# A change to a kernel

A Trainium2 kernel in raw Bass. Each change is traced through the code before it is run; then its result is given, and at the end why.

## The inputs

From the reference program:

~~~python
D_MODEL = 1024
BATCH = 1
SEQ = 512
DEPTH = 1
HEAD_DIM = 128
DN_HEADS = D_MODEL // 256
DN_WIDTH = DN_HEADS * HEAD_DIM
CONV_WIDTH = 4
CHUNK = 64
SWA_GROUPS = ((128, 1), (512, 4), (2048, 16))
N_GROUPS = 3
SWA_HEADS = D_MODEL // 256
SWA_WIDTH = SWA_HEADS * HEAD_DIM
ROPE_DIM = HEAD_DIM // 4
ROPE_THETA = 500000.0
N_BRANCHES = 2
EPS = 1e-6
NEG_INF = -1e30
IN_SIZES = (3 * DN_WIDTH, DN_WIDTH, DN_HEADS, DN_HEADS,
            N_GROUPS * SWA_WIDTH, N_GROUPS * SWA_WIDTH, N_GROUPS * SWA_WIDTH, SWA_WIDTH,
            N_BRANCHES * D_MODEL)
IN_COLS = sum(IN_SIZES)
DEPTH_2 = 2
N_MEM = 256
GRID_W = 64
Q_BLOCK = 128
NEG_INF_2 = -1e30
D_FF = 2816
MLA_HEADS = 8
MLA_Q_LORA = 256
MLA_KV_LORA = 128
MLA_NOPE = 64
MLA_ROPE = 32
MLA_QK = MLA_NOPE + MLA_ROPE
MLA_V = 64
ROPE_THETA_2 = 10000.0
SWA_HEADS_2 = 4
SWA_KV_HEADS = 2
SWA_GROUP = SWA_HEADS_2 // SWA_KV_HEADS
SWA_DH = 64
SWA_WINDOW = 128
NA_HEADS = 4
NA_DH = 64
NA_KR = 8
NA_KC = 16
MEM_HEADS = 4
def setup_inputs(seed=0):
    out = dict(first_inputs(seed))
    for name, value in second_inputs(seed + 1).items():
        if name != "x":
            out[name + "_2"] = value
    return out
def setup_inputs(seed=0):
    import zlib
    import numpy as np
    out = dict(_drawn_inputs(seed))
    spreads = {}
    factors = {'norm_w': 3.901,
     'dn_dt_bias': 8.0,
     'dn_norm_w': 5.719,
     'q_norm_w': 8.0,
     'k_norm_w': 8.0,
     'ffn1_norm_2': 4.515,
     'mla_q_norm_2': 6.844,
     'mla_kv_norm_2': 3.129,
     'mla_q_gain_2': 6.515,
     'mla_k_gain_2': 6.236,
     'swa_q_gain_2': 8.0,
     'swa_k_gain_2': 8.0,
     'swa_sink_2': 6.525,
     'na_q_gain_2': 8.0,
     'na_k_gain_2': 8.0,
     'mem_norm_x_2': 8.0,
     'mem_norm_m_2': 8.0,
     'mem_q_gain_2': 8.0,
     'mem_k_gain_2': 8.0,
     'ffn2_norm_2': 7.004}
    for name, (base, spread) in spreads.items():
        noise = np.random.default_rng([zlib.crc32(name.encode()), seed]).standard_normal(out[name].shape)
        drawn = base * np.exp(spread * noise) if base else spread * noise
        out[name] = __import__('jax').numpy.asarray(drawn.astype(out[name].dtype))
    for name, factor in factors.items():
        out[name] = (out[name] * factor).astype(out[name].dtype)
    return out
~~~

## The kernel

This version passes the check below. Parts that the changes do not touch are left out, as marked.

~~~python
# ... lines 1 to 3 stand in the diff
from concourse import mybir
F32 = mybir.dt.float32
F32R = mybir.dt.float32r
ALU = mybir.AluOpType
ACT = mybir.ActivationFunctionType
AX = mybir.AxisListType
P = 128
T = 512
TT = T // P
D = 1024
KT = D // P
EPS = 1e-6
NEG = -1e30
LOWEST = -3.0e38
RING = 4
SLOT = 11 * P
HD = 128
NH = 4
CONV = 4
CHUNK = 64
WINDOWS = ((128, 1), (512, 4), (2048, 16))
NG = 3
# ... lines 26 to 30 left out
GRID_W = 64
MLA_HEADS, NOPE, ROPE2, MLA_V = 8, 64, 32, 64
QK2 = NOPE + ROPE2
DH = 64
SWA_WINDOW = 128
NA_KR, NA_KC = 8, 16
GRP = ((0, 512), (512, 256), (768, 256))
class Tally:
    def __init__(self, credit):
        self.credit, self.count, self.turn, self.per = credit, {}, None, {}
# ... lines 41 to 46 left out
    def ready(self, s, k=1):
        self.count.setdefault((s.name, "ready"), self.credit.get(s.name, 0))
        return self._next((s.name, "ready"), k)
    def passed(self, s, value):
        self.count[(s.name, "ready")] = value
    def free(self, s, k=1):
        return self._next((s.name, "free"), k)
    @contextmanager
    def loop(self, engine, n, ready=(), free=()):
        per = {(s.name, "ready"): k for s, k in ready} | {(s.name, "free"): k for s, k in free}
        for s, _ in ready:
            self.count.setdefault((s.name, "ready"), self.credit.get(s.name, 0))
        before = {k: self.count.get(k, 0) for k in per}
        with engine.Fori(0, n) as turn:
            self.turn, self.per = turn, per
            yield turn
            self.turn, self.per = None, {}
        for k, moved in per.items():
            assert self.count.get(k, 0) - before[k] == moved, (k, self.count.get(k, 0) - before[k], moved)
            self.count[k] = before[k] + n * moved
class Scope:
    def __init__(self, nc, ctx, part, credit):
        self.nc, self.ctx, self.part, self.credit, self.sems = nc, ctx, part, credit, {}
    def sb(self, name, *shape, dtype=F32, ctx=None):
        ctx = self.ctx if ctx is None else ctx
        return ctx.enter_context(self.nc.sbuf_tensor(f"{self.part}_{name}", [P, *shape], dtype))
# ... lines 73 to 78 left out
def psum_banks(nc, ctx):
    return [ctx.enter_context(nc.psum_tensor(f"bank{i}", [P, 512], F32)) for i in range(8)]
GRID_C = 16
# ... lines 82 to 88 left out
    def __init__(self, nc, sc, banks, xT, ones, own_h=True, slot=SLOT):
        self.nc, self.banks, self.xT, self.ones = nc, banks, xT, ones
# ... lines 91 to 94 left out
            self.h_hi = sc.sb("h_hi", KT, T, dtype=F32R)
        self.sq = sc.sb("squares", 2, T)
        self.rstd = sc.sb("rstd", T)
        self.w_full = [sc.sem(f"w_full{i}") for i in range(RING)]
        self.strip_done = sc.sem("strip_done", RING)
# ... lines 100 to 110 left out
        self.x_done = sc.sem("x_done", 2)
# ... lines 112 to 114 left out
    slot = at % RING
    e.wait_ge(sh.strip_done, seen.free(sh.strip_done))
    width = src.shape[-1]
# ... lines 118 to 120 left out
    slot = at % RING
    e.wait_ge(sh.w_full[slot], seen.ready(sh.w_full[slot], 16))
    return sh.ring[:, slot, :]
def norm_pool(e, seen, sh, src, width=T, wait_x=True, first=False, also=None):
# ... lines 125 to 136 left out
        sq = sh.tile_sq[:, k % 2, 0:width]
# ... lines 138 to 142 left out
def norm_pe(e, seen, sh, width=T):
# ... lines 144 to 158 left out
def norm_act(e, seen, sh, width=T, rstd=None):
# ... lines 160 to 166 left out
def norm_dve(e, seen, sh, src, out, gain, done, width=T, tiles=KT):
# ... lines 168 to 206 left out
        self.h_hi, self.h_lo = sc.sb("h_hi", KT, T, dtype=F32R), sc.sb("h_lo", KT, T, dtype=F32R)
# ... lines 208 to 241 left out
def halves_mm(e, out, hv, at, i, hi, lo, start, stop):
    cols = slice(i * P, (i + 1) * P)
    return three_mm(e, out, hv.high(at)[:, cols], hv.low(at)[:, cols], hi, lo, start, stop)
def halves_here(e, seen, sh, hv, at, mixed=False):
# ... lines 246 to 257 left out
def ffn_pe(e, seen, sh, hv, at, more_norm=None):
    h0 = seen.ready(sh.h_done, KT) - KT
    def turn(first):
        for j in range(2):
            e.wait_ge(sh.act_done, seen.free(sh.act_done))
            for part in range(2):
                s = at + 2 * j + part
                e.wait_ge(hv.w_lo_done, seen.ready(hv.w_lo_done))
                seen.ready(sh.w_full[s % RING], 16)
                for k in range(KT):
                    if first and j == 0 and part == 0:
                        e.wait_ge(sh.h_done, h0 + k + 1)
                    mm = halves_mm(e, sh.banks[2 * j + part][:, :], hv, s, k, hv.h_hi[:, k, :],
                                   hv.h_lo[:, k, :], k == 0, k == KT - 1)
                mm.then_inc(sh.strip_done, 1)
                if first and j == 1 and part == 0:
                    norm_pe(e, seen, sh)
                    if more_norm is not None:
                        more_norm()
# ... lines 277 to 301 left out
def h_high_act(e, sh, gain, done, hi, k, x_written=None):
# ... lines 303 to 305 left out
def h_low_dve(e, seen, sh, hv, gain, k, hi=None, lo=None):
# ... lines 307 to 311 left out
def ffn_act(e, seen, sh, hv, at, next_width=None, next_gain=None, x_before=2, norm=None, next_square=None):
# ... lines 313 to 319 left out
    def tile(f, j, width, split=True):
# ... lines 321 to 355 left out
def ffn_dve(e, seen, sh, hv, at, next_width=None, next_gain=None, norm=None, residual=None):
# ... lines 357 to 362 left out
    def tile(f, j, width, split=True):
# ... lines 364 to 391 left out
    for n in range(KT):
        width = W_OUT if n < KT - 1 else next_width
# ... lines 394 to 399 left out
        e.scalar_tensor_tensor(out=x, in0=sh.banks[4 + n % 2][:, :], scalar=0.5, in1=x,
                               op0=ALU.mult, op1=ALU.add).then_inc(sh.x_done, 1)
# ... lines 402 to 405 left out
class Jobs:
    def __init__(self, sc, sq=None, tmp=None, sum_banks=(2, 3)):
        self.sum_banks = sum_banks
        self.g = sc.sb("gained", 2, T)
        self.sq = sc.sb("job_squares", 2, T) if sq is None else sq
        self.rs = sc.sb("job_rstd", 2, T)
# ... lines 412 to 415 left out
        self.lned = sc.sem("job_lned")
# ... lines 417 to 426 stand in the diff
                e.wait_ge(jb.gained, seen.free(jb.gained))
                if "needs" in job:
                    e.wait_ge(*job["needs"])
                for i, part in enumerate(job["parts"]):
                    if job.get("halves"):
                        at = halves_here(e, seen, sh, hv, at, mixed)
                        for m, (off, (hi, lo)) in enumerate(part):
                            mm = halves_mm(e, banks[j % 2][:, 0:job["width"]], hv, at - 1, off // P, hi, lo,
                                           i == 0 and m == 0, i == len(job["parts"]) - 1 and m == len(part) - 1)
                        mm.then_inc(sh.strip_done, 1)
                        continue
                    w = strip_here(e, seen, sh, at)
                    at += 1
                    for m, (off, rhs) in enumerate(part):
                        mm = e.matmul(banks[j % 2][r0:r0 + rn, 0:job["width"]], w[:, off:off + rn], rhs,
                                      start=(i == 0 and m == 0),
                                      stop=(i == len(job["parts"]) - 1 and m == len(part) - 1))
                    mm.then_inc(sh.strip_done, 1)
            if turn == "finish" and j > 0:
                job, b = jobs[j - 1], (j - 1) % 2
# ... lines 447 to 463 stand in the diff
                w = job["width"]
                e.wait_ge(sh.strip_done, seen.ready(sh.strip_done, len(job["parts"])))
                e.wait_ge(jb.summed, seen.free(jb.summed))
                src = sh.banks[j % 2][r0:r0 + rn, 0:w]
                if "by" in job:
                    e.wait_ge(jb.gained, job["number"])
                    src = jb.g[r0:r0 + rn, j % 2, 0:w]
                e.activation(jb.sq[r0:r0 + rn, j % 2, 0:w], src, ACT.Square).then_inc(jb.squared, 1)
                if hv is not None and job.get("split", True):
                    split_strip_act(e, seen, sh, hv, at + j + 2, KT * P)
            if turn == "finish" and j > 0:
                job, b = jobs[j - 1], (j - 1) % 2
# ... lines 476 to 482 stand in the diff
        yield
# ... lines 484 to 492 stand in the diff
                w = job["width"]
# ... lines 494 to 498 left out
                e.wait_ge(jb.done, seen.free(jb.done))
# ... lines 500 to 542 left out
def jobs_dve(e, seen, sh, jb, jobs, hv=None, at=0):
    for _ in jobs_dve_steps(e, seen, sh, jb, jobs, hv, at):
        pass
def jobs_loop(sh, jb, at, jobs, hv=None):
    n = len(jobs)
    strips = sum(len(j["parts"]) for j in jobs)
    own = sum(j.get("rope") == "own" for j in jobs)
    blocks = sum(j.get("rope") == "blocks" for j in jobs)
    slots = {}
    for i in range(strips):
        slots[(at + i) % RING] = slots.get((at + i) % RING, 0) + 16
    pe_r = [(sh.w_full[s], k) for s, k in slots.items()] + [(jb.squared, n)]
    pe_f = [(jb.gained, n), (jb.rstd, n)]
    act_r = [(sh.strip_done, strips), (jb.summed, n), (jb.lned, n)]
    act_f = [(jb.summed, n), (jb.done, n)]
    dve_r = [(jb.squared, n), (jb.gained, n), (jb.rstd, n)]
    if own or blocks:
        dve_r.append((jb.roped, 3 * own + 4 * blocks))
    if hv is not None:
        act_r += [(s, 16 * strips // RING) for s in sh.w_full]
        dve_r.append((hv.w_hi_done, strips))
        pe_r = [(hv.w_lo_done, strips)] + pe_r[len(slots):]
    return pe_r, pe_f, act_r, act_f, dve_r, [(jb.done, n)], strips
class Attn:
    def __init__(self, sc, keys, s_banks, t_banks, o_banks, big, slots=8):
        self.sb_, self.tb, self.ob = s_banks, t_banks, o_banks
        self.keys = keys
        self.sc, self.p, self.pt = big
        self.nm = sc.sb("neg_max", slots)
        self.mx = sc.sb("row_max", slots)
        self.sums = sc.sb("row_sums", slots)
        self.es = sc.sb("sink_exp", slots)
        self.rec = sc.sb("row_recip", slots)
        self.scored = sc.sem("at_scored")
        self.biased = sc.sem("at_biased", len(s_banks))
        self.maxed = sc.sem("at_maxed")
        self.exped = sc.sem("at_exped", 2)
        self.turned = sc.sem("at_turned")
        self.pt_done = sc.sem("at_pt_done", len(t_banks))
        self.pv_done = sc.sem("at_pv_done", 2)
        self.sunk = sc.sem("at_sunk")
        self.recip = sc.sem("at_recip")
        self.o_done = sc.sem("at_o_done", len(o_banks))
def chunks(unit):
    n = len(unit["vs"])
    return [range(c, min(c + 4, n)) for c in range(0, n, 4)]
def attn_pe_steps(e, seen, sh, at_, units, ident):
    seg = [0]
# ... lines 591 to 596 stand in the diff
            b = at_.sb_[seg[0] % len(at_.sb_)]
            free = at_.exped if bias is None else at_.biased
# ... lines 599 to 606 stand in the diff
            b = at_.tb[chunk[0] % len(at_.tb)]
            e.wait_ge(at_.pt_done, seen.free(at_.pt_done))
            for i, kt in enumerate(ch):
                mm = e.transpose(banks[b][:, i * P:(i + 1) * P], at_.p[:, u % 2, kt * P:(kt + 1) * P],
# ... lines 611 to 616 stand in the diff
        e.wait_ge(at_.pt_done, seen.ready(at_.pt_done, len(chunks(unit))))
        if unit["first"]:
            e.wait_ge(at_.o_done, seen.free(at_.o_done))
        vs = unit["vs"]
        for i, v in enumerate(vs):
            mm = e.matmul(banks[at_.ob[ob]][:, c0:c0 + unit["dv"]], at_.pt[:, u % 2, i * P:(i + 1) * P], v,
                          start=(i == 0), stop=(i == len(vs) - 1))
        mm.then_inc(at_.pv_done, 1)
# ... lines 625 to 639 stand in the diff
            yield
    values(n - 1)
    yield
def attn_pe(e, seen, sh, at_, units, ident):
    for _ in attn_pe_steps(e, seen, sh, at_, units, ident):
        pass
def attn_act_steps(e, seen, sh, at_, units):
    banks = sh.banks
    seg = [0]
    chunk = [0]
    def exps(u):
        unit = units[u]
        nk = sum(s[2] for s in unit["segs"])
        e.wait_ge(at_.maxed, seen.ready(at_.maxed))
        src = at_.sc[:, u % 2, 0:nk] if unit["segs"][0][3] is not None else \
            banks[at_.sb_[seg[0] % len(at_.sb_)]][:, 0:nk]
        seg[0] += len(unit["segs"])
        s = unit["slot"]
        e.activation(at_.p[:, u % 2, 0:nk], src, ACT.Exp, bias=at_.nm[:, s:s + 1],
                     accum_out=at_.sums[:, s:s + 1]).then_inc(at_.exped, 1)
        if unit.get("sink") is not None and unit["last"]:
            e.activation(at_.es[:, s - TT + 1:s + 1], at_.nm[:, s - TT + 1:s + 1], ACT.Exp,
                         bias=unit["sink"]).then_inc(at_.sunk, 1)
    def copies(u):
        e.wait_ge(at_.pv_done, seen.free(at_.pv_done))
        for ch in chunks(units[u]):
            b = at_.tb[chunk[0] % len(at_.tb)]
            e.wait_ge(at_.turned, seen.ready(at_.turned))
            e.copy(at_.pt[:, u % 2, ch[0] * P:(ch[-1] + 1) * P],
# ... lines 669 to 681 stand in the diff
        pass
def attn_dve_steps(e, seen, sh, at_, units, finish):
    banks = sh.banks
    seg = [0]
    def maxima(u):
        unit = units[u]
        nk = sum(s[2] for s in unit["segs"])
        s = unit["slot"]
        if unit["segs"][0][3] is not None:
            e.wait_ge(at_.exped, seen.free(at_.exped))
            if len(unit["segs"]) == 1:
                (_, _, n, bias), = unit["segs"]
                e.wait_ge(at_.scored, seen.ready(at_.scored))
# ... lines 695 to 719 left out
    def store(n_units, ob, slots, out, dv, sink=False):
# ... lines 721 to 724 left out
        if sink:
            e.wait_ge(at_.sunk, seen.ready(at_.sunk, ns // TT))
            e.tensor_tensor(sums, sums, at_.es[:, slots[0]:slots[-1] + 1], ALU.add).then_inc(at_.recip, 1)
# ... lines 728 to 730 left out
        for h in range(ns // TT):
            o = banks[at_.ob[ob]][:, h * TT * dv:(h + 1) * TT * dv].rearrange("p (t d) -> p t d", t=TT)
            r = spread(at_.rec[:, slots[0] + h * TT:slots[0] + (h + 1) * TT], dv)
# ... lines 734 to 745 stand in the diff
            store(*finish[u])
        yield
def attn_dve(e, seen, sh, at_, units, finish):
    for _ in attn_dve_steps(e, seen, sh, at_, units, finish):
        pass
def take_turns(turns, **parts):
    for name in turns:
        if name in parts:
            next(parts[name])
def attn_loop(at_, units, n_store, sinks=0):
    n = len(units)
    segs = sum(len(u["segs"]) for u in units)
    ch = sum(len(chunks(u)) for u in units)
    bias = units[0]["segs"][0][3] is not None
    pe_r = [(at_.exped, n), (at_.pt_done, ch)]
    pe_f = [(at_.exped, n), (at_.pt_done, ch), (at_.o_done, n_store)] + ([(at_.biased, segs)] if bias else [])
    act_r = [(at_.maxed, n), (at_.turned, ch)]
    act_f = [(at_.pv_done, n)]
    dve_r = [(at_.scored, segs), (at_.pv_done, n), (at_.recip, n_store * (2 if sinks else 1))]
    if bias:
        dve_r.append((at_.biased, segs))
    if sinks:
        dve_r.append((at_.sunk, sinks))
    dve_f = [(at_.exped, n)]
    return pe_r, pe_f, act_r, act_f, dve_r, dve_f
# ... lines 771 to 784 left out
def merged(*lists):
    out, sems = {}, {}
    for lst in lists:
        for s, k in lst:
            out[s.name] = out.get(s.name, 0) + k
            sems[s.name] = s
    return [(sems[n], k) for n, k in out.items()]
def layers_program(nc, banks, xT, const, A, out, stored):
    credit = {}
    with ExitStack() as ctx:
        sc = Scope(nc, ctx, "L", credit)
        c = lambda name: const[:, CONSTS[name][0]:CONSTS[name][0] + CONSTS[name][1]]
        ones, ones64, ident = c("ones"), c("ones64"), c("ident")
        sh = Shared(nc, sc, banks, xT, ones, own_h=False)
        with ExitStack() as ffn_memory:
            hv = Halves(sc, ffn_memory, sh.ring_lo)
        jb = Jobs(sc, hv.tmp, hv.up, (2,))
        big = [sc.sb(n, 2, T) for n in ("scores", "probs", "probsT")]
        qk = sc.sb("qk", 8, T)
# ... lines 804 to 814 left out
        at_ = Attn(sc, T, [4, 5], [3], [6, 7], big, 8 * TT)
# ... lines 816 to 822 left out
        o_tok = area(TT, D)
# ... lines 824 to 842 left out
        turned = sc.sem("o_turned")
# ... lines 844 to 867 left out
        def k_parts(n_strips, ks, cols, src, width=T):
# ... lines 869 to 873 left out
        def stores(kind, dst, n_groups):
            n, out = 2 * TT, {}
            for i in range(n_groups):
                swa = kind == "mix" and i in (4, 5)
                slots = range(i % 2 * n + 2 * n * swa, (i % 2 + 1) * n + 2 * n * swa)
                out[min((i + 1) * n + 3, n_groups * n + 1)] = (
                    n, i % 2, list(slots), lambda h, i=i: dst[:, :, (2 * i + h) * DH:(2 * i + h + 1) * DH], DH, swa)
            return out
        def plan(layer):
# ... lines 883 to 912 left out
            def units(kind):
                out = []
                for h in range(MLA_HEADS if kind == "mla" else 4):
                    for t in range(TT):
# ... lines 917 to 924 left out
                        else:
# ... lines 926 to 928 left out
                            needs = [(jb.done, jobs_before + 2 * MLA_HEADS + tile + 2), (padded, layer * 8 + tile + 2)]
                        if kind in ("swa", "na"):
                            k0, k1 = max(0, t - 1), min(TT, t + 2)
# ... lines 932 to 940 left out
                        if kind == "mem":
                            k1 = NMEM // P
                            v = lambda kt, h=h: v_mem[:, kt, h * DH:(h + 1) * DH]
                            needs = [(jb.done, jobs_before + 2 * MLA_HEADS + 8 + 3 + h // 2)]
                        out.append(dict(segs=[(q, k[:, k0 * P:k1 * P], (k1 - k0) * P, bias)],
                                        vs=[v(kt) for kt in range(k0, k1)], slot=slot, dv=DH,
                                        out=(h // 2 % 2, (h % 2 * TT + t) * DH), first=(h % 2 == 0 and t == 0),
                                        needs=needs if t == 0 and (h % 2 == 0 or kind == "mla") else [],
                                        sink=sinks[h] if kind == "swa" else None, last=t == TT - 1))
                return out
# ... lines 951 to 956 stand in the diff
        mix_turns += ["unit", "unit", "row"] * 4
        mix_turns += ["unit"] * 4 + ["norm"] + ["unit"] * 2 + ["norm_used"] + ["unit"] * 2 + ["row"]
        mix_turns += ["unit"] * 2 + ["row"] + ["unit"] * 6
        mem_turns = ["job"] * 5 + ["unit"] * (1 + 4 * TT)
        v_at = 2 * FT + 2 * KT
        sna_at = v_at + 4 + 5 + 2 * MLA_HEADS
# ... lines 963 to 970 left out
        with nc.Block() as block:
            @block.sync
            def _(e):
                seen = Tally(credit)
                for layer in range(LAYERS):
                    g, mix_jobs, mem_jobs, mix_units, mem_units = plans[layer]
                    at0 = layer * strips
# ... lines 978 to 1009 left out
            def _(e):
# ... lines 1011 to 1015 left out
                for layer in range(LAYERS):
# ... lines 1017 to 1065 left out
                    def rows_pe():
                        for f in range(KT):
# ... lines 1068 to 1072 left out
                            for t in range(TT):
                                mm = e.transpose(bank[:, t * P:(t + 1) * P], o_tok[:, t, f * P:(f + 1) * P], ident)
# ... lines 1075 to 1081 stand in the diff
                    def mix_out(n, ks):
                        for k in ks:
# ... lines 1084 to 1089 left out
                    for n in range(2):
                        e.wait_ge(sh.x_done, seen.free(sh.x_done))
                        halves_here(e, seen, sh, hv, at + n, True)
                        mix_out(n, range(6))
                    e.wait_ge(at_.o_done, 2 + 10 * layer + 8)
# ... lines 1095 to 1139 left out
            def _(e):
# ... lines 1141 to 1147 left out
                for layer in range(LAYERS):
# ... lines 1149 to 1209 left out
                    def group_norms():
                        for i in range(3):
                            c0, n = GRP[i]
# ... lines 1213 to 1220 left out
                            e.activation(numbers, numbers, ACT.Ln, scale=1.0 / n, bias=EPS).then_inc(g_sq, 1)
                            e.wait_ge(g_sq, seen.ready(g_sq))
                            e.activation(numbers, numbers, ACT.Exp, scale=-0.5).then_inc(g_rstd, 1)
                            yield
                    def rows_act():
                        for f in range(KT):
                            e.wait_ge(turned, seen.ready(turned))
                            if f < 6:
                                e.mul(hv.h_hi[:, f, :], banks[2][:, :], g("grp")[:, f:f + 1]).then_inc(o_hi_done, 1)
                            else:
                                e.mul(grid_rows(jb.g[:, f - 6, :]), grid_tiles(banks[f - 2][:, :]),
                                      g("grp")[:, f:f + 1]).then_inc(o_rows_done, 1)
                                e.wait_ge(o_rows_done, 2 * layer + f - 5)
                                e.copy(hv.h_hi[:, f, :], jb.g[:, f - 6, :]).then_inc(o_hi_done, 1)
# ... lines 1235 to 1241 stand in the diff
                    next(rows)
                    norm_act(e, seen, sh, NMEM, rstd=lat_rstd)
# ... lines 1244 to 1256 left out
                    take_turns(mem_turns, job=jobs_act_steps(e, seen, sh, jb, mem_jobs, hv, at0 + mem_q_at - 1),
                               unit=attn_act_steps(e, seen, sh, at_, mem_units))
# ... lines 1259 to 1276 left out
            def _(e):
# ... lines 1278 to 1284 left out
                for layer in range(LAYERS):
# ... lines 1286 to 1357 left out
                    def scale_groups():
                        for i in range(3):
                            c0, n = GRP[i]
# ... lines 1361 to 1366 left out
                    def rows_dve():
                        for f in range(KT):
# ... lines 1369 to 1375 left out
                                x = e.tensor_tensor(hv.h_lo[:, f, :], jb.g[:, f - 6, :], hi, ALU.subtract)
# ... lines 1377 to 1383 stand in the diff
                    next(rows)
                    next(rows)
                    e.wait_ge(turned, 10 * layer + KT)
# ... lines 1387 to 1391 left out
                    for n in range(KT):
# ... lines 1393 to 1398 left out
                        e.tensor_tensor(x, banks[n % 2][:, :], x, ALU.add).then_inc(sh.x_done, 1)
# ... lines 1400 to 1403 left out
                    take_turns(mem_turns, job=jobs_dve_steps(e, seen, sh, jb, mem_jobs, hv, at0 + mem_q_at - 1, True),
                               unit=attn_dve_steps(e, seen, sh, at_, mem_units, stores("mem", o_mem, 2)))
# ... lines 1406 to 1485 left out
    first = pe.index(("E", 0, 0))
    number = [i % 8 if i < first else (i - first) % 6 for i in range(len(pe))]
    before = [max((j for j in range(i) if number[j] == number[i]), default=None) for i in range(len(pe))]
# ... lines 1489 to 1534 left out
V_FIRST = 1 + 16 + 4
def block1_program(nc, banks, xT, x_lo, const, A):
    credit = {}
    with ExitStack() as ctx:
        sc = Scope(nc, ctx, "B", credit)
        c = lambda name: const[:, CONSTS[name][0]:CONSTS[name][0] + CONSTS[name][1]]
        ones, ident = c("ones"), c("ident")
        sh = Shared(nc, sc, banks, xT, ones, slot=KT * P)
        jb = Jobs(sc)
        zs = sc.sb("silu_z", 2 * NH, T)
        val_first = sc.sb("first_values", TT, NH * HD)
        hv = Halves1(sc, sh.ring_lo)
# ... lines 1547 to 1565 left out
        dn, at = place(0, 12, T)
        dn_v, dn_q, dn_k = dn[:, 0:4, :], dn[:, 4:8, :], dn[:, 8:12, :]
        aT, at = place(at, TT, 512)
        LT, at = place(at, TT, 512)
        Dm, at = place(at, TT, 512)
        DT, at = place(at, TT, 512)
        egc, at = place(at, TT, 512)
        kbe, at = place(at, TT, 512)
        kd, at = place(at, TT, 512)
        vb, at = place(at, TT, 512)
        gU, at = place(at, 2, 512)
        bI, at = place(at, 2, 512)
        vnew, state = jb.g, jb.sq
        ba_rows = jb.tmp[0:8, :]
        val, at = place(4 * T, TT, (NG - 1) * 512)
        qk, at = place(at, 12, T)
        big = []
        for _ in range(3):
            ap, at = place(at, 2, 1280)
            big.append(ap)
        o_tok, at = place(at, TT, 512)
        o_swaT = qk[:, 0:4, :]
        late, _ = place(43 * T, 5 * T)
        assert at <= 43 * T
        merged_hi, merged_lo = rounded(4, KT, T), rounded(32, KT, T)
        dn_hi, dn_lo = rounded(24, NH, T), rounded(28, NH, T)
# ... lines 1592 to 1598 stand in the diff
        const_load = sc.sem("const_load")
        ba_copied = sc.sem("gate_rows_copied")
# ... lines 1601 to 1616 left out
        turned = sc.sem("o_turned")
# ... lines 1618 to 1620 left out
        merged_done = sc.sem("merged_done", 2)
# ... lines 1622 to 1629 left out
        (BETA, GATE, EGC, EGR, NGC, BEGC, T0, T1, T2, T3) = range(10)
        num = lambda i: ab[:, i, :]
# ... lines 1632 to 1668 stand in the diff
                  "act": {n: i + 1 for i, n in enumerate(act_order)},
                  "dve": {n: i + 1 for i, n in enumerate(dve_order)}}
# ... lines 1671 to 1675 left out
        with nc.Block() as block:
            @block.sync
            def _(e):
# ... lines 1679 to 1713 left out
            def _(e):
# ... lines 1715 to 1879 left out
                with seen.loop(e, NG - 1, ready=[(hv.w_lo_done, 4), (v_done, TT)]):
# ... lines 1881 to 1886 left out
                        mm.then_inc(sh.strip_done, 1)
# ... lines 1888 to 1901 stand in the diff
                        mm = e.transpose(banks[f][:, tok(t)], o_tok[:, t, f * P:(f + 1) * P], ident)
                    mm.then_inc(turned, 1)
                e.wait_ge(oT_done, NH)
                with seen.loop(e, KT // 2, ready=[(hv.w_lo_done, 8)], free=[(merged_done, 2)]):
                    for j in range(2):
                        e.wait_ge(merged_done, seen.free(merged_done))
                        for i in range(4):
# ... lines 1909 to 1912 left out
                            hi, lo = ((sh.h_hi, x_lo), (sh.h_hi, x_lo), (dn_hi, dn_lo), (swa_hi, swa_lo))[i]
                            for k in range(ks):
                                mm = halves_mm(e, banks[4 * j + i][:, :], hv, at + 4 * j + i, k, hi[:, k, :],
# ... lines 1916 to 1927 stand in the diff
            def _(e):
                seen = Tally(credit)
                e.dma_start(const[:, 0:N_CONSTS], A["consts"]).then_inc(const_load, 16)
                e.dma_start(gains[:, :], A["gains1"]).then_inc(loads, 16)
# ... lines 1932 to 1938 stand in the diff
                table()
# ... lines 1940 to 1943 left out
                for k in range(KT):
                    e.wait_ge(sh.h_done, k + 1)
                    e.copy(sh.h_hi[:, k, :], h_full[:, k, :]).then_inc(h_up, 1)
# ... lines 1947 to 2016 left out
                for ck in range(T // CHUNK):
# ... lines 2018 to 2022 left out
                    if ck % 2:
# ... lines 2024 to 2029 left out
                        e.copy(val_first[:, tile, :], banks[6 + tile % 2][:, :]).then_inc(v_done, 1)
                e.wait_ge(act_s, len(act_order))
                renorm_act(e, seen, sh, jb, renorm_o)
                with seen.loop(e, NG - 1, ready=[(sh.strip_done, 4)] + [(s, 16) for s in sh.w_full]) as it:
                    for i in range(4):
                        e.wait_ge(sh.strip_done, seen.ready(sh.strip_done))
# ... lines 2036 to 2045 stand in the diff
                    e.wait_ge(oT_done, f + 1)
                    e.copy(swa_hi[:, f, :], o_swaT[:, f, :]).then_inc(branch_up, 1)
                with seen.loop(e, KT // 2, ready=[(sh.strip_done, 8), (merged_sum, 2)] + [(s, 32) for s in sh.w_full],
                               free=[(merged_done, 2)]) as it:
                    for j in range(2):
                        e.wait_ge(merged_done, seen.free(merged_done))
# ... lines 2052 to 2057 left out
                        e.copy(merged_hi[:, it * 2 + j, :], jb.rs[:, 0, :]).then_inc(merged_up, 1)
# ... lines 2059 to 2062 left out
            def _(e):
                seen = Tally(credit)
                e.sem_inc(sh.x_done, 2)
# ... lines 2066 to 2072 stand in the diff
                for k in range(KT):
                    e.wait_ge(x_load[k], 16)
                e.tensor_scalar(qg[:, :], g("q"), HD ** -0.5, None, ALU.mult).then_inc(scaled, 1)
# ... lines 2076 to 2239 left out
                e.wait_ge(jb.done, 2 + 8 + 4)
                for h in range(NH):
                    e.tensor_tensor(dn_v[:, h, :], dn_v[:, h, :], zs[:, h, :], ALU.mult).then_inc(gated, 1)
                with seen.loop(e, NG - 1, ready=[(hv.w_hi_done, 4)]):
                    for i in range(4):
                        split_strip_dve(e, seen, sh, hv, V_FIRST + 4 + i + 2, KT * P)
                seen.ready(sh.strip_done, 12)
                seen.free(jb.done, 12)
# ... lines 2248 to 2259 stand in the diff
                        .then_inc(oT_done, 1)
                for i, (hi, lo, src) in enumerate(((dn_hi, dn_lo, dn_v), (swa_hi, swa_lo, o_swaT))):
# ... lines 2262 to 2265 left out
                with seen.loop(e, KT // 2, ready=[(sh.strip_done, 8), (sig_done, 4), (prod, 4), (merged_done, 2),
                                                  (merged_up, 2), (hv.w_hi_done, 8)]) as it:
                    for j in range(2):
# ... lines 2269 to 2271 left out
                        e.wait_ge(merged_done, seen.ready(merged_done) - 1)
# ... lines 2273 to 2279 left out
                        e.tensor_tensor(jb.rs[:, 0, :], jb.rs[:, 0, :], jb.rs[:, 1, :],
                                        ALU.add).then_inc(merged_sum, 1)
                        e.wait_ge(merged_up, seen.ready(merged_up))
                        e.tensor_tensor(merged_lo[:, it * 2 + j, :], jb.rs[:, 0, :],
                                        merged_hi[:, it * 2 + j, :].bitcast(F32), ALU.subtract)\
                            .then_inc(merged_done, 1)
                e.wait_ge(x_back, 16 * KT)
                for n in range(KT):
                    if n < KT - 2:
# ... lines 2289 to 2295 stand in the diff
def rows_first(w, n):
# ... lines 2297 to 2302 left out
def layout2(a):
# ... lines 2304 to 2316 left out
    sq, skk, sv = swa[..., :256], swa[..., 256:384], swa[..., 384:]
    nq, nk, nv = na[..., :256], na[..., 256:512], na[..., 512:]
# ... lines 2319 to 2347 left out
    for t, k0, k1 in ((0, 0, 2), (1, 0, 3), (3, 2, 4)):
        qr, qc, kt, kr_, kc = np.ix_(range(8), range(GRID_C), range(k0, k1), range(8), range(GRID_C))
        qcol, kcol = t * GRID_C + qc, kt * GRID_C + kc
        c0 = np.clip(qcol - NA_KC // 2, 0, GRID_W - NA_KC)
# ... lines 2352 to 2360 left out
    qkv, z, b, al, sq, sk, sv, sz, gates = (w[:, o[i]:o[i + 1]] for i in range(9))
# ... lines 2362 to 2409 left out
    win = np.stack([np.where((d >= 0) & (d <= w) & (d % dil == 0), 0.0, NEG) for w, dil in WINDOWS], 1)
# ... lines 2411 to 2423 left out
        banks = psum_banks(nc, ctx)
        with ExitStack() as whole:
            xT = whole.enter_context(nc.sbuf_tensor("residual", [P, KT, T], F32))
        x_lo = ctx.enter_context(nc.sbuf_tensor("h_low", [P, KT, T], F32R))
# ... lines 2428 to 2443 left out
~~~

## The check

Each version is built for the chip and then run in the instruction-level simulator with its race detector on. The run must end, and the outputs must be finite and agree with the reference within bounds. A version can fail by a data race, a semaphore race, a deadlock, NaN or inf, wrong values, a read of memory that it has not written, or a refusal by the build. The simulator fills memory that was never written with NaN and refuses most reads of bytes that still belong to an earlier tile.

## Change 1, to the kernel above

~~~diff
--- before.py
+++ after.py
@@ -1,3 +1,4 @@
+import itertools
 from contextlib import ExitStack, contextmanager
 import numpy as np
 import concourse.bass as bass
@@ -417,10 +418,12 @@
         self.rstd = sc.sem("job_rstd_done", len(sum_banks))
         self.roped = sc.sem("job_roped")
         self.done = sc.sem("job_done", 2)
-def jobs_pe_steps(e, seen, sh, jb, at, jobs, hv=None, mixed=False, early=99):
+def jobs_pe_steps(e, seen, sh, jb, at, jobs, hv=None, mixed=False, early=(), sum_banks=None):
     banks = sh.banks
+    sum_banks = jb.sum_banks if sum_banks is None else sum_banks
+    fewer = len(jb.sum_banks) - len(sum_banks)
     for j in range(len(jobs) + 1):
-        for turn in (("finish", "begin") if j >= early else ("begin", "finish")):
+        for turn in (("finish", "begin") if j in early else ("begin", "finish")):
             if turn == "begin" and j < len(jobs):
                 job = jobs[j]
                 r0, rn = job["rows"]
@@ -447,17 +450,18 @@
                 ones, kn = job["ones"]
                 width = job["width"]
                 e.wait_ge(jb.squared, seen.ready(jb.squared))
-                e.wait_ge(jb.rstd, seen.free(jb.rstd))
-                e.matmul(banks[jb.sum_banks[b % len(jb.sum_banks)]][:, 0:width], ones[0:kn, :], jb.sq[0:kn, b, 0:width], start=True,
+                e.wait_ge(jb.rstd, seen.free(jb.rstd) + fewer)
+                e.matmul(banks[sum_banks[b % len(sum_banks)]][:, 0:width], ones[0:kn, :], jb.sq[0:kn, b, 0:width], start=True,
                          stop=True).then_inc(jb.summed, 1)
         yield
 def jobs_pe(e, seen, sh, jb, at, jobs, hv=None, mixed=False):
     for _ in jobs_pe_steps(e, seen, sh, jb, at, jobs, hv, mixed):
         pass
     return at + sum(len(job["parts"]) for job in jobs)
-def jobs_act_steps(e, seen, sh, jb, jobs, hv=None, at=0, early=99):
+def jobs_act_steps(e, seen, sh, jb, jobs, hv=None, at=0, early=(), sum_banks=None):
+    sum_banks = jb.sum_banks if sum_banks is None else sum_banks
     for j in range(len(jobs) + 1):
-        for turn in (("finish", "begin") if j >= early else ("begin", "finish")):
+        for turn in (("finish", "begin") if j in early else ("begin", "finish")):
             if turn == "begin" and j < len(jobs):
                 job = jobs[j]
                 r0, rn = job["rows"]
@@ -476,7 +480,7 @@
                 w = job["width"]
                 e.wait_ge(jb.summed, seen.ready(jb.summed))
                 e.wait_ge(jb.done, seen.free(jb.done))
-                e.activation(jb.rs[:, b, 0:w], sh.banks[jb.sum_banks[b % len(jb.sum_banks)]][:, 0:w], ACT.Ln, scale=job["scale"],
+                e.activation(jb.rs[:, b, 0:w], sh.banks[sum_banks[b % len(sum_banks)]][:, 0:w], ACT.Ln, scale=job["scale"],
                              bias=EPS).then_inc(jb.lned, 1)
                 e.wait_ge(jb.lned, seen.ready(jb.lned))
                 e.activation(jb.rs[:, b, 0:w], jb.rs[:, b, 0:w], ACT.Exp, scale=-0.5).then_inc(jb.rstd, 1)
@@ -484,9 +488,9 @@
 def jobs_act(e, seen, sh, jb, jobs, hv=None, at=0):
     for _ in jobs_act_steps(e, seen, sh, jb, jobs, hv, at):
         pass
-def jobs_dve_steps(e, seen, sh, jb, jobs, hv=None, at=0, count_strips=False, early=99):
+def jobs_dve_steps(e, seen, sh, jb, jobs, hv=None, at=0, count_strips=False, early=()):
     for j in range(len(jobs) + 1):
-        for turn in (("finish", "begin") if j >= early else ("begin", "finish")):
+        for turn in (("finish", "begin") if j in early else ("begin", "finish")):
             if turn == "begin" and j < len(jobs):
                 job = jobs[j]
                 r0, rn = job["rows"]
@@ -591,6 +595,8 @@
     chunk = [0]
     banks = sh.banks
     def scores(u):
+        if units[u]["segs"][0][3] is not None:
+            seen.free(at_.exped)
         for need in units[u].get("needs", ()):
             e.wait_ge(*need)
         for q, k, nk, bias in units[u]["segs"]:
@@ -599,8 +605,7 @@
             e.wait_ge(free, seen.free(free))
             e.matmul(banks[b][:, 0:nk], q, k, start=True, stop=True).then_inc(at_.scored, 1)
             seg[0] += 1
-        if units[u]["segs"][0][3] is not None:
-            seen.free(at_.exped)
+            yield
     def turn(u):
         e.wait_ge(at_.exped, seen.ready(at_.exped))
         for ch in chunks(units[u]):
@@ -611,6 +616,7 @@
                                  ident[:, :])
             mm.then_inc(at_.turned, 1)
             chunk[0] += 1
+            yield
     def values(u):
         unit = units[u]
         ob, c0 = unit["out"]
@@ -625,15 +631,17 @@
     n = len(units)
     ahead = 2 if len(units[0]["segs"]) == 1 else 1
     for u in range(ahead):
-        scores(u)
+        for _ in scores(u):
+            pass
     yield
     for u in range(n):
+        turned, scored = turn(u), scores(u + ahead) if u + ahead < n else ()
         if ahead == 2:
-            turn(u)
-        if u + ahead < n:
-            scores(u + ahead)
-        if ahead == 1:
-            turn(u)
+            for _ in itertools.chain(turned, scored):
+                pass
+        else:
+            for _ in itertools.zip_longest(scored, turned):
+                pass
         if u > 0:
             values(u - 1)
         if u < n - 1:
@@ -669,13 +677,14 @@
                    banks[b][:, 0:len(ch) * P]).then_inc(at_.pt_done, 1)
             chunk[0] += 1
     n = len(units)
-    for u in range(2):
+    ahead = 2 if len(units[0]["segs"]) == 1 else 1
+    for u in range(ahead):
         exps(u)
     yield
     for u in range(n):
         copies(u)
-        if u + 2 < n:
-            exps(u + 2)
+        if u + ahead < n:
+            exps(u + ahead)
         yield
 def attn_act(e, seen, sh, at_, units):
     for _ in attn_act_steps(e, seen, sh, at_, units):
@@ -734,12 +743,13 @@
             x = e.tensor_tensor(out(h), o, r, ALU.mult)
         x.then_inc(at_.o_done, 1)
     n = len(units)
-    for u in range(2):
+    ahead = 2 if len(units[0]["segs"]) == 1 else 1
+    for u in range(ahead):
         maxima(u)
         if u in finish:
             store(*finish[u])
     yield
-    for u in range(2, n + 2):
+    for u in range(ahead, n + ahead):
         if u < n:
             maxima(u)
         if u in finish:
@@ -951,6 +961,7 @@
             mix_units = units("mla") + units("swa") + units("na")
             mem_units = units("mem")
             return g, mix_jobs, mem_jobs, mix_units, mem_units
+        sums_first = range(6, 2 * MLA_HEADS + 8 + 1)
         mix_turns = ["job"] * 5 + ["unit"]
         for i in range(20):
             mix_turns += ["unit", "unit"] + {17: ["norm"], 18: ["norm_used"]}.get(i, []) + ["job"]
@@ -1075,7 +1086,7 @@
                             mm.then_inc(turned, 1)
                             yield
                     rows = rows_pe()
-                    take_turns(mix_turns, job=jobs_pe_steps(e, seen, sh, jb, at, mix_jobs, hv, True, 6),
+                    take_turns(mix_turns, job=jobs_pe_steps(e, seen, sh, jb, at, mix_jobs, hv, True, sums_first),
                                unit=attn_pe_steps(e, seen, sh, at_, mix_units, ident), row=rows)
                     at += 2 * MLA_HEADS + 8
                     assert at == at0 + mix_out_at
@@ -1235,7 +1246,7 @@
                             yield
                     strips_before(seen, at0 + sna_at)
                     norms, rows = group_norms(), rows_act()
-                    take_turns(mix_turns, job=jobs_act_steps(e, seen, sh, jb, mix_jobs, hv, at0 + sna_at - 2 * MLA_HEADS, 6),
+                    take_turns(mix_turns, job=jobs_act_steps(e, seen, sh, jb, mix_jobs, hv, at0 + sna_at - 2 * MLA_HEADS, sums_first),
                                unit=attn_act_steps(e, seen, sh, at_, mix_units), norm=norms, row=rows)
                     next(norms)
                     next(rows)
@@ -1377,7 +1388,7 @@
                             x.then_inc(oT_done, 1)
                             yield
                     scales, rows = scale_groups(), rows_dve()
-                    take_turns(mix_turns, job=jobs_dve_steps(e, seen, sh, jb, mix_jobs, hv, at0 + sna_at - 2 * MLA_HEADS, True, 6),
+                    take_turns(mix_turns, job=jobs_dve_steps(e, seen, sh, jb, mix_jobs, hv, at0 + sna_at - 2 * MLA_HEADS, True, sums_first),
                                unit=attn_dve_steps(e, seen, sh, at_, mix_units, stores("mix", o_tok, 8)),
                                norm_used=scales, row=rows)
                     next(scales)
@@ -1592,7 +1603,7 @@
         swa_hi, swa_lo = rounded(16, NH, T), rounded(20, NH, T)
         for i in range(2):
             hv.elsewhere[V_FIRST + 2 + i] = rounded(44 + 2 * i, KT * P)
-        at_ = Attn(sc, 1280, [5, 6, 7], [0, 1], [2, 3], big)
+        at_ = Attn(sc, 1280, [5, 6, 7], [3], [4], big)
         loads = sc.sem("small_loads")
         tables = sc.sem("table_loads")
         x_load = [sc.sem(f"x_load{k}") for k in range(KT)]
@@ -1632,37 +1643,35 @@
         renorm_qk = [dict(src=dn[:, 4 + i, :], scale=1.0, factor=HD ** -0.5 if i < 4 else 1.0) for i in range(8)]
         renorm_o = [dict(src=dn[:, i, :], scale=1.0 / HD, factor=g("o")) for i in range(4)]
         sw_jobs = []
-        for hl in range(2):
+        for h in range(NH):
             for gi in range(NG):
                 for r in range(2):
-                    sw_jobs.append(dict(halves=True, parts=[[(k * P, (sh.h_hi[:, k, :], x_lo[:, k, :])) for k in range(KT)]], rows=(0, P), width=T,
-                                        ones=(ones, P), scale=1.0 / HD,
+                    sw_jobs.append(dict(halves=True, rows=(0, P), width=T, ones=(ones, P), scale=1.0 / HD,
+                                        parts=[[(k * P, (sh.h_hi[:, k, :], x_lo[:, k, :])) for k in range(KT)]],
                                         gain=(qg if r == 0 else g("k"))[:, gi:gi + 1], rope="blocks",
                                         cos=k2("cos"), sin=k2("sin"),
-                                        dest=(qk[:, (hl * NG + gi) * 2 + r, :], P)))
+                                        dest=(qk[:, (h % 2 * NG + gi) * 2 + r, :], P)))
         win = k2("win").rearrange("p (g j) -> p g j", g=NG)
-        def units(it):
-            out = []
-            for hl in range(2):
-                for t in range(TT):
-                    segs, vs = [], []
-                    for gi in range(NG):
-                        k0 = max(0, t - 1) if gi == 0 else 0
-                        j = (hl * NG + gi) * 2
-                        nk = (t + 1 - k0) * P
-                        j0 = (k0 - t + 3) * P
-                        segs.append((qk[:, j, t * P:(t + 1) * P], qk[:, j + 1, k0 * P:(t + 1) * P], nk,
-                                     win[:, gi, j0:j0 + nk]))
-                        v, c0 = (val, (gi - 1) * NH * HD) if gi else (val_first, 0)
-                        vs += [v[:, kt, bass.ds((it * 2 + hl) * HD + c0, HD)] for kt in range(k0, t + 1)]
-                    out.append(dict(segs=segs, vs=vs, slot=hl * TT + t, dv=HD, out=(hl, t * HD),
-                                    first=(t == 0)))
-            return out
-        def stores(it):
-            f = lambda hl: (lambda h: o_tok[:, :, bass.ds((it * 2 + hl) * HD, HD)])
-            return {5: (4, 0, list(range(0, 4)), f(0), HD), 8: (4, 1, list(range(4, 8)), f(1), HD)}
-        jl = lambda at: jobs_loop(sh, jb, at, sw_jobs, hv)
-        al = lambda: attn_loop(at_, units(0), 2)
+        sw_units, sw_stores = [], {}
+        for h in range(NH):
+            for t in range(TT):
+                segs, vs = [], []
+                for gi in range(NG):
+                    k0 = max(0, t - 1) if gi == 0 else 0
+                    j = (h % 2 * NG + gi) * 2
+                    nk = (t + 1 - k0) * P
+                    j0 = (k0 - t + 3) * P
+                    segs.append((qk[:, j, t * P:(t + 1) * P], qk[:, j + 1, k0 * P:(t + 1) * P], nk,
+                                 win[:, gi, j0:j0 + nk]))
+                    v, c0 = (val, (gi - 1) * NH * HD) if gi else (val_first, 0)
+                    vs += [v[:, kt, h * HD + c0:(h + 1) * HD + c0] for kt in range(k0, t + 1)]
+                sw_units.append(dict(segs=segs, vs=vs, slot=h % 2 * TT + t, dv=HD, out=(0, t * HD), first=(t == 0),
+                                     needs=[(jb.done, 2 + 8 + 4 + 6 * (h + 1))] if t == 0 else []))
+            sw_stores[min(4 * h + 5, 4 * NH)] = (TT, 0, list(range(h % 2 * TT, (h % 2 + 1) * TT)),
+                                                 lambda _, h=h: o_tok[:, :, h * HD:(h + 1) * HD], HD)
+        sw_turns = ["job"] * 7 + ["unit"]
+        sw_turns += ["job", "job", "unit", "job", "job", "unit", "job", "unit", "job", "unit"] * (NH - 1) + ["unit"] * TT
+        sw_first = range(2 * len(sw_jobs) // NH, len(sw_jobs) + 1, len(sw_jobs) // NH)
         pe_order, act_order, dve_order = delta_order()
         bank_no, bank_before = delta_banks(pe_order)
         number = {"pe": {n: i + 1 for i, n in enumerate(pe_order)},
@@ -1888,14 +1897,9 @@
                     e.wait_ge(v_done, seen.ready(v_done, TT))
                 at += 8
                 e.wait_ge(jb.done, 2 + 8 + 4)
-                seen.ready(jb.done, 12)
-                j_, a_ = jl(at), al()
-                with seen.loop(e, 2, ready=merged(j_[0], a_[0], [(jb.done, 12), (at_.o_done, 2)]),
-                               free=merged(j_[1], a_[1])) as it:
-                    jobs_pe(e, seen, sh, jb, at, sw_jobs, hv)
-                    e.wait_ge(jb.done, seen.ready(jb.done, 12))
-                    attn_pe(e, seen, sh, at_, units(it), ident)
-                    e.wait_ge(at_.o_done, seen.ready(at_.o_done, 2))
+                take_turns(sw_turns, job=jobs_pe_steps(e, seen, sh, jb, at, sw_jobs, hv, False, sw_first, (2,)),
+                           unit=attn_pe_steps(e, seen, sh, at_, sw_units, ident))
+                e.wait_ge(at_.o_done, 1 + NH)
                 at += 24
                 for f in range(NH):
                     for t in range(TT):
@@ -1916,12 +1920,14 @@
                                                lo[:, k, :], k == 0, k == ks - 1)
                             mm.then_inc(sh.strip_done, 1)
                 at += 32
-                e.wait_ge(merged_done, seen.ready(merged_done, KT))
+                all_merged = seen.ready(merged_done, KT)
                 for n in range(KT):
                     e.wait_ge(sh.x_done, seen.free(sh.x_done))
                     halves_here(e, seen, sh, hv, at + n)
                     for k in range(KT):
-                        mm = halves_mm(e, banks[4 + n % 2][:, :], hv, at + n, k, merged_hi[:, k, :],
+                        if n == 0 and k in (0, KT - 1):
+                            e.wait_ge(merged_done, all_merged - (k == 0))
+                        mm = halves_mm(e, banks[n % 2][:, :], hv, at + n, k, merged_hi[:, k, :],
                                        merged_lo[:, k, :], k == 0, k == KT - 1)
                     mm.then_inc(sh.strip_done, 1)
             @block.scalar
@@ -1932,7 +1938,7 @@
                 e.dma_start(conv[:, :, :], A["conv"].rearrange("p (a b) -> p a b", a=12)).then_inc(loads, 16)
                 e.sem_inc(jb.rstd, 2)
                 e.sem_inc(at_.exped, 2)
-                e.sem_inc(at_.pt_done, 2)
+                e.sem_inc(at_.pt_done, 1)
                 e.sem_inc(conv_act, 3)
                 e.sem_inc(z_done, 1)
                 table = lambda: e.preload_act_table_set("natural_log_exp_and_others")
@@ -2036,10 +2042,8 @@
                         split_strip_act(e, seen, sh, hv, V_FIRST + 4 + i + 2, KT * P)
                     for t in range(TT):
                         e.copy(val[:, t, bass.ds(it * 512, 512)], banks[4 + t][:, :]).then_inc(v_done, 1)
-                j_, a_ = jl(0), al()
-                with seen.loop(e, 2, ready=merged(j_[2], a_[2]), free=merged(j_[3], a_[3])) as it:
-                    jobs_act(e, seen, sh, jb, sw_jobs, hv, V_FIRST + 12)
-                    attn_act(e, seen, sh, at_, units(it))
+                take_turns(sw_turns, job=jobs_act_steps(e, seen, sh, jb, sw_jobs, hv, V_FIRST + 12, sw_first, (2,)),
+                           unit=attn_act_steps(e, seen, sh, at_, sw_units))
                 for f in range(NH):
                     e.copy(dn_hi[:, f, :], dn_v[:, f, :]).then_inc(branch_up, 1)
                 for f in range(NH):
@@ -2066,7 +2070,7 @@
                 e.sem_inc(jb.gained, 2)
                 e.sem_inc(jb.done, 2)
                 e.sem_inc(at_.biased, 3)
-                e.sem_inc(at_.o_done, 2)
+                e.sem_inc(at_.o_done, 1)
                 e.sem_inc(conv_done, 3)
                 e.sem_inc(merged_done, 2)
                 e.wait_ge(loads, 2 * 16)
@@ -2248,12 +2252,8 @@
                 seen.ready(jb.squared, 12)
                 e.wait_ge(scaled, 1)
                 e.wait_ge(tables2, 16)
-                j_, a_ = jl(0), al()
-                with seen.loop(e, 2, ready=merged(j_[4], a_[4], [(sh.strip_done, 12)]),
-                               free=merged(j_[5], a_[5])) as it:
-                    seen.ready(sh.strip_done, 12)
-                    jobs_dve(e, seen, sh, jb, sw_jobs, hv, V_FIRST + 12)
-                    attn_dve(e, seen, sh, at_, units(it), stores(it))
+                take_turns(sw_turns, job=jobs_dve_steps(e, seen, sh, jb, sw_jobs, hv, V_FIRST + 12, True, sw_first),
+                           unit=attn_dve_steps(e, seen, sh, at_, sw_units, sw_stores))
                 for f in range(NH):
                     e.wait_ge(turned, f + 1)
                     e.tensor_tensor(o_swaT[:, f, :], banks[f][:, :], zs[:, NH + f, :], ALU.mult)\
@@ -2289,7 +2289,7 @@
                         split_strip_dve(e, seen, sh, hv, V_FIRST + 68 + n + 2, KT * P)
                     e.wait_ge(sh.strip_done, seen.ready(sh.strip_done))
                     x = xT[:, n, :]
-                    e.tensor_tensor(x, banks[4 + n % 2][:, :], x, ALU.add).then_inc(sh.x_done, 1)
+                    e.tensor_tensor(x, banks[n % 2][:, :], x, ALU.add).then_inc(sh.x_done, 1)
         return list(sc.sems.values())
 def jb_conv(jb, i):
     return (jb.g[:, 0, :], jb.g[:, 1, :], jb.rs[:, 0, :])[i]
~~~

### Trace

1. Hunks in the diff's order.
   - Import: `itertools`.
   - `jobs_*_steps`: `early` becomes a set of steps. PE and ACT take `sum_banks`, and the rstd wait gains `fewer`.
   - `attn_pe_steps`: `scores` and `turn` become generators, the `at_.exped` tally moves to the top of `scores`, and the two interleave when `ahead` is 1.
   - ACT and DVE attention: `ahead` is 2 or 1.
   - Layers program: `sums_first` replaces 6.
   - Block 1 `Attn`: score banks 5, 6, 7, transpose bank 3, output bank 4, with credits of `pt_done` and `o_done` set to 1.
   - Block 1 jobs and units: 24 jobs and 16 units are unrolled and woven by `sw_turns`. Three `Fori` loops go.
   - Output projection: the `merged_done` wait is split and banks 4, 5 become 0, 1.

2. Layers program. `range(6, 25)` covers j = 6 to 24. With 24 mix jobs that is exactly the old `j >= 6`. Memory jobs get `()`, equal to the old 99. `jb.sum_banks` is (2,), so `fewer` is 0. Units there have one segment, so `ahead` is 2 and `itertools.chain(turned, scored)` runs the turn first, as before. For biased units `seen.free(at_.exped)` only counts, so moving it changes no emitted wait. This part emits the same stream.

3. Turn counts in block 1. `sw_turns` holds 7 + 3 × 6 = 25 jobs and 1 + 3 × 4 + 4 = 17 units. Jobs yield 24 + 1 = 25 times. PE attention yields 1, then 15, then 1, making 17. ACT yields 1 + 16, and DVE 1 + len(range(1, 17)) = 17. Every generator is run to its final yield.

4. Does summing in one bank collide? `Jobs(sc)` has banks (2, 3), so `fewer` is 1. ACT gives rstd a credit of 2, and 8 + 4 renorm jobs precede. Assuming the tally stands at 12, as the old loop also needed, the first wait is 13 + 1 = 14, the credit plus all twelve. For new job j the wait is 14 + j, so job j−1's Exp is done, and its Ln read of bank 2 precedes that. The first wait also shows that bank 3's last renorm Ln is over before any transpose writes there. Banks are disjoint: jobs 0, 1; sums 2; transposes 3; output 4; scores 5 to 7.

5. Credits. `self.pt_done` is created with `len(t_banks)` = 1 and `sem_inc(at_.pt_done, 1)` matches. `o_done` is 1 against `sem_inc(at_.o_done, 1)`. `biased` remains 3 and `exped` 2.

6. Attention order, with U_k the k-th unit turn. PE in U_k runs scores(k) woven with turn(k−1), then values(k−2). The three segments of k need `biased` of unit k−1, given in DVE's U_(k−1). Turn(k−1) needs exp(k−1), given in ACT's U_(k−1). Its second chunk needs the first chunk copied; ACT's copies(k−1) opens U_k and needs pv of k−3 and, for each chunk, `turned` from that chunk's own transposes, which PE issues before it needs the copy. DVE's maxima(k) needs scored(k), which PE reaches without DVE's U_k. Largest unit, t = 3: 2 + 4 + 4 = 10 blocks, 3 chunks, 1280 columns, the width of `big`. With `scored` equal to `()` at u = 15, `zip_longest` runs the turn alone. No cycle.

7. Can the single output bank deadlock or be overwritten? Stores stand at `min(4 * h + 5, 16)`: 5, 9, 13, 16. Store(0) in U5 needs pv(3), which PE issues at the end of U5 without store(0). Values(4), in U6, waits `o_done` ≥ 2, which is credit 1 plus store(0). Store(3) in U16 waits pv(15), which PE issues in its last turn. `lambda _, h=h` receives the inner index 0 in `_`, so the head stays bound. Four values groups share the bank, each `start` on its own 128 columns. The Trainium skill's PSUM page says `first_mm` clears bits and leaves data, and the groups finish one after another, so earlier columns stay.

8. Is qk overwritten while being read? Job 12 (head 2) reuses `qk[:, 0, :]`, read by units 0 to 3. The turns run 7, 8, U1, 9, 10, U2, 11, U3, 12, U4, 13. The destination is written when job 12 finishes, in DVE's step 13. By then DVE has taken scored for unit 3 in U3, so PE's reads have completed. Job 18 finishes in step 19, after U7 and U8, which covers head 1's units 4 to 7.

9. Are qk values ready for units? Unit 0 waits `jb.done` ≥ 2 + 8 + 4 + 6 = 20, jobs 0 to 5; job 5 finishes in step 6, before U0. Unit 4 waits 26 in U4; step 12 is in `range(12, 25, 6)` on all three engines and finishes job 11. Unit 12 waits 38; step 24 finishes job 23 before U12. PE's begin of each job needs splits made two steps earlier, so nothing waits ahead of itself.

10. Probability and statistics buffers. exp(u+1) writes `p[(u+1)%2]`, last used by u−1, and ACT passed copies(u−1), which waited for those transposes. copies(u) writes `pt[u%2]` after pv(u−2). maxima(u) writes `sc[u%2]` after exp(u−2). Slots repeat after eight units: exp(8) overwrites `sums` slot 0 after `maxed` of unit 8 in U8, while store(0) read it in U5. Closed by DVE's order and that wait.

11. Static slices replace `bass.ds`. `val[:, kt, h*HD+c0:(h+1)*HD+c0]` ends at 1024 for h = 3, c0 = 512, inside 1024 columns. `val_first` ends at 512. Strips run in the order h, gi, r, as with `it*2+hl`, so the untouched loads still match. Strip numbers reach V_FIRST+12+23+2 = 58, clear of the shown `elsewhere` keys 23 and 24. PE adds 24 as before. DVE drops `seen.ready(sh.strip_done, 12)` twice for `count_strips=True`; the counting line is left out, but the mix jobs already rely on the same argument.

12. After attention, PE waits `o_done` ≥ 1 + NH = 5. Its transposes use banks 0 to 3. Job reads of 0, 1 and 2 precede `jb.done` ≥ 38, and bank 3's last copy precedes the `pt_done` taken by values(15). ACT writes `dn_hi` at once. By the printed offsets it lies over the score buffer (24T on). ACT's last exp read is complete, because copies(15) waited `turned`, which followed `exped` of 15. DVE's writes there precede `maxed`.

13. Output projection. `all_merged` is credit 2 + 8 = 10. At k = 0 the wait is 9: tiles 0 to 6 are merged, so merged_hi and merged_lo 0 to 6 are written. At k = 7 the wait is 10, before tile 7 is read. The last writer of banks 0 and 1 in the merge loop is j = 0 of turn 3, tile 6; its reads feed its sum and precede its `merged_done`, the ninth count. Tile 7 uses banks 4 to 7. This is why the banks move to 0 and 1, and DVE reads `banks[n % 2]` to match.

14. No fault was met. The riskiest accesses are the reuse of qk by heads 2 and 3, closed by DVE's scored wait in maxima before the job's finish, and the early first matmul into bank 0, closed by `all_merged - (k == 0)`. The residual doubt is the left-out strip counting and rope lines. The forecast is that the version passes.

Verdict before the run: it passes the check (chance of passing: 83 in 100).

### Result

The version passed the check. It also gave the right result on a Trainium2 chip.

## Why change 1 passed

A near version failed with a data race:

~~~text
PsumBankConflict: PSUM bank conflict (core 0): PE WRITE(bank2) and the earlier Activation READ(bank2) both use PSUM bank 2, partitions 0-31, and nothing orders them: the earlier instruction is Activation instruction #181 and engine PE is only synchronized with Activation instructions through #179.
Prior Instruction I-3580 : ACT Activation wait:S[B_job_done]>=13 out=[dt.float32@B_job_rstd_set:[[1024, 128], [1, 512]]] in=[dt.float32@bank2_set:[[512, 128], [1, 512]], 0.000001, 0.0078125, 0] func=ActivationFunctionType.Ln  update:S[B_job_lned]++1
[cut]
~~~

From that version to this one:

~~~diff
--- before.py
+++ after.py
@@ -451,5 +451,5 @@
                 width = job["width"]
                 e.wait_ge(jb.squared, seen.ready(jb.squared))
-                e.wait_ge(jb.rstd, seen.free(jb.rstd))
+                e.wait_ge(jb.rstd, seen.free(jb.rstd) + fewer)
                 e.matmul(banks[sum_banks[b % len(sum_banks)]][:, 0:width], ones[0:kn, :], jb.sq[0:kn, b, 0:width], start=True,
                          stop=True).then_inc(jb.summed, 1)
~~~

The easiest place to break is the shared sum bank. In block 1 `sum_banks` becomes `(2,)`, while `jb.rstd` still starts with the two credits of `e.sem_inc(jb.rstd, 2)`. Two credits fit the old alternation of banks 2 and 3, since the job before used the other bank.

The line that holds is `e.wait_ge(jb.rstd, seen.free(jb.rstd) + fewer)` with `fewer` = 2 - 1 = 1. After 12 renorm jobs, job j's sum waits for 14 + j. Less the two credits, that is 12 + j finished jobs, so job j-1's Exp is done. The Ln that read bank 2 comes before that Exp.

The near version lacks `+ fewer`. Job 1's sum then waits for 14, which is only the 12 renorm jobs. The message names an ACT Ln on bank 2 that waits `B_job_done` >= 13, the thirteenth job's, so job 0's. The conflicting PE write is likely job 1's sum; PE is synchronized through #179, likely job 1's Square, and the Ln is #181.

The rule comes from the message and from the Trainium skill's PSUM page: a TensorE write and a ScalarE read of one bank and quadrant must be ordered.

The trace in hindsight. The forecast was right. Step 4 decided it: 13 + 1 = 14, then 14 + j, so job j-1 is finished before bank 2 is rewritten. The near version's failure confirms that this wait carries the order.

Step 14 ranked qk reuse and the first matmul into bank 0 above this wait; the near run shows the wait was at least as sharp.

Steps resting on left-out lines include 4 (the tally at 12), 9 (splits two strips ahead), 11 (`count_strips` and the unshown loads) and 12 (the offset unit of `rounded`). The pass settles those doubts for the simulator, and the correct chip run is reported too.

To carry over. When a change makes alternating PSUM sum banks into one, recount the credit wait that frees the bank: the wait must cover the immediately preceding job's read, not the one two jobs back.
